# A change to a kernel

A Trainium2 kernel in Tile. Each change is traced through the code before it is run; then its result is given, and at the end why.

## The inputs

From the reference program:

~~~python
D_MODEL = 1024
BATCH = 1
SEQ = 2048
DEPTH = 1
D_MIX = D_MODEL
CONV_CH = D_MIX // 2
CONV_GROUPS = 8
CONV_WIDTH = 31
SB_HEADS = 8
SB_HEAD_DIM = 64
SB_WIDTH = SB_HEADS * SB_HEAD_DIM
Q_BLOCK = 128
D_FF = int(math.ceil((8 * D_MODEL / 3) / 256) * 256)
IN_COLS = 2 * CONV_CH + 3 * SB_WIDTH
EPS = 1e-6
kernel_name = "hymba_conformer_stickbreaking_sandwich"
_drawn_inputs = setup_inputs
def setup_inputs(seed: int = 0) -> dict:
    key = jax.random.key(seed)
    ks = jax.random.split(key, 16)
    nrm = jax.random.normal
    def gain(k, shape):
        return 1.0 + 0.05 * nrm(k, shape, jnp.float32)
    return {
        "x": nrm(ks[0], (BATCH, SEQ, D_MODEL), jnp.float32),
        "g_pre_mix": gain(ks[1], (DEPTH, D_MODEL)),
        "w_in": nrm(ks[2], (DEPTH, D_MODEL, IN_COLS), jnp.float32) * D_MODEL ** -0.5,
        "conv_w": nrm(ks[3], (DEPTH, CONV_WIDTH, 1, CONV_CH), jnp.float32) * CONV_WIDTH ** -0.5,
        "conv_b": 0.02 * nrm(ks[4], (DEPTH, CONV_CH), jnp.float32),
        "conv_ln_g": gain(ks[5], (DEPTH, CONV_CH)),
        "conv_ln_b": 0.02 * nrm(ks[6], (DEPTH, CONV_CH), jnp.float32),
        "attn_norm_g": gain(ks[7], (DEPTH, SB_HEADS, SB_HEAD_DIM)),
        "w_out": nrm(ks[8], (DEPTH, D_MIX, D_MODEL), jnp.float32) * D_MIX ** -0.5,
        "g_post_mix": gain(ks[9], (DEPTH, D_MODEL)),
        "g_pre_ffn": gain(ks[10], (DEPTH, D_MODEL)),
        "w_gate": nrm(ks[11], (DEPTH, D_MODEL, D_FF), jnp.float32) * D_MODEL ** -0.5,
        "w_up": nrm(ks[12], (DEPTH, D_MODEL, D_FF), jnp.float32) * D_MODEL ** -0.5,
        "w_down": nrm(ks[13], (DEPTH, D_FF, D_MODEL), jnp.float32) * D_FF ** -0.5,
        "g_post_ffn": gain(ks[14], (DEPTH, D_MODEL)),
    }
def setup_inputs(seed=0):
    import zlib
    import numpy as np
    out = dict(_drawn_inputs(seed))
    spreads = {}
    factors = {'conv_b': 3.474, 'conv_ln_b': 6.38}
    for name, (base, spread) in spreads.items():
        noise = np.random.default_rng([zlib.crc32(name.encode()), seed]).standard_normal(out[name].shape)
        drawn = base * np.exp(spread * noise) if base else spread * noise
        out[name] = __import__('jax').numpy.asarray(drawn.astype(out[name].dtype))
    for name, factor in factors.items():
        out[name] = (out[name] * factor).astype(out[name].dtype)
    return out
~~~

## The kernel

This version passes the check below. Parts that the changes do not touch are left out, as marked.

~~~python
from collections import Counter
from contextlib import ExitStack
from itertools import cycle
import concourse.bass as bass
import concourse.tile as tile
from concourse import mybir
from concourse.masks import make_identity
from concourse._compat import with_exitstack
F32 = mybir.dt.float32
F32R = mybir.dt.float32r
BF16 = mybir.dt.bfloat16
AF = mybir.ActivationFunctionType
ALU = mybir.AluOpType
AX = mybir.AxisListType
PSUM = bass.MemoryType.PSUM
DRAM = bass.MemoryType.DRAM
P = 128
S = 2048
D = 1024
KT = D // P
CH = 512
CB = CH // P
NH = 8
DH = 64
FF = 2816
NF = FF // P
G = 512
NG = S // G
TT = G // P
CW = 31
PAD = CW - 1
EPS = 1e-6
NEG = -1e30
NOM = 4
NA = 6
PLAN = (
# ... lines 37 to 69 left out
LATE = 1.14
LAG = 4
FOLD = 3
BACK = 5
class Side:
    def __init__(self, gen, scale=1.0):
        self.gen = gen
        self.scale = scale
        self.pos = 0.0
        self.wait = None
        self.over = False
    def step(self):
        if self.over or (self.wait is not None and not self.wait()):
            return False
        self.wait = None
        try:
            r = next(self.gen)
        except StopIteration:
            self.over = True
            return False
        if callable(r):
            self.wait = r
        else:
            self.pos += r * self.scale
        return True
    def reach(self, pos):
        while self.pos < pos and self.step():
            pass
# ... lines 98 to 111 left out
def layer_kernel(ctx: ExitStack, tc: tile.TileContext, x, xT, g_pre_mix, w_in, conv_w, conv_b, ln_g, ln_b,
                 attn_g, w_out, g_post_mix, g_pre_ffn, w_gate, w_up, w_down, g_post_ffn, out):
    nc = tc.nc
    cp = ctx.enter_context(tc.tile_pool(name="consts", bufs=1))
    dp = ctx.enter_context(tc.tile_pool(name="scratch", bufs=1, space=DRAM))
    wp = ctx.enter_context(tc.tile_pool(name="weights", bufs=2))
    rp = ctx.enter_context(tc.tile_pool(name="rows", bufs=3))
    sp = ctx.enter_context(tc.tile_pool(name="small", bufs=2))
    mm = ctx.enter_context(tc.tile_pool(name="mm", bufs=3, space=PSUM))
    idr = cp.tile([P, P], F32R, name="idr")
    id32 = idr.bitcast(F32)
    nhalf = cp.tile([P, 8], F32, name="nhalf")
    nc.gpsimd.memset(nhalf, -0.5)
    rstd1 = cp.tile([P, S // P], F32, name="rstd1")
    rstd2 = cp.tile([P, S // P], F32, name="rstd2")
    hd = [dp.tile([P, D], F32, name=f"hd{t}") for t in range(S // P)]
    waiting = []
    def const(pool, name, src, shape):
        t = pool.tile(shape, F32, name=name)
        waiting.append((t, src))
        return t
    def load_consts(n):
        for t, src in waiting[:n]:
            nc.sync.dma_start(t, src)
        del waiting[:n]
    gpm = const(cp, "gpm", g_pre_mix, [P, KT])
    def bank(name):
        return mm.tile([P, G], F32, tag="mm", name=name)
    def ev(name, dt=F32, n=G):
        return rp.tile([P, n], dt, tag="ev", name=name, bufs=4)
    def row(name):
        return rp.tile([P, D], F32, tag="row", name=name, bufs=4)
    def gain(src):
        t = rp.tile([P, D], F32, tag="gain", name="gain", bufs=1)
        nc.sync.dma_start(t, src.partition_broadcast(P))
        return t
    def rstd_of(dst, ss, n, tag="ms"):
        w = dst.shape[-1]
        m = sp.tile([P, 8], F32, tag=tag, name=tag, bufs=4)
        nc.gpsimd.tensor_scalar(m[:, 0:w], ss, 1.0 / n, EPS, ALU.mult, ALU.add)
        nc.gpsimd.tensor_tensor(dst, m[:, 0:w], nhalf[:, 0:w], ALU.pow)
    def rms_of(dst, src):
        ss = sp.tile([P, 1], F32, tag="ss", name="ss", bufs=4)
        nc.scalar.activation(ev("junk", BF16, D), src, AF.Square, accum_out=ss)
        rstd_of(dst, ss, D)
    kept = {}
    def load_w(w, dst=None):
        src, n = w
        H = wp.tile([P, D], F32R, tag="wH", name="wH", bufs=3) if dst is None else dst[0]
        L = wp.tile([P, D], F32R, tag="wL", name="wL", bufs=3) if dst is None else dst[1]
# ... lines 162 to 166 left out
        raw = wp.tile([P, D], F32, tag="raw", name="raw")
# ... lines 168 to 170 left out
        kept[key] = [dp.tile([P, D], F32, name=f"w{i}_{len(kept)}") for i in "HL"]
# ... lines 172 to 174 left out
    class Weights:
        def __init__(self, srcs, ahead=2):
            self.srcs = list(srcs)
            self.tiles = []
            self.n = 0
            self.ahead = ahead
        def next(self):
            while len(self.tiles) < min(self.n + 1 + self.ahead, len(self.srcs)):
                self.tiles.append(load_w(self.srcs[len(self.tiles)]))
            self.n += 1
            return self.tiles[self.n - 1]
    def split(ps, H, L):
        nc.scalar.activation(H, ps, AF.Copy)
        nc.vector.tensor_tensor(L, ps, H.bitcast(F32), ALU.subtract)
    def dense(pss, WH, WL, aH, aL):
        for k in range(KT):
            kc = slice(k * P, (k + 1) * P)
            for t, ps in enumerate(pss):
                nc.tensor.matmul(ps, WL[:, kc], aH[t](k), start=k == 0, stop=False)
            for t, ps in enumerate(pss):
                nc.tensor.matmul(ps, WH[:, kc], aH[t](k), start=False, stop=False)
            for t, ps in enumerate(pss):
                nc.tensor.matmul(ps, WH[:, kc], aL[t](k), start=False, stop=k == KT - 1)
    def to_col(rows, k, Hs, Ls, g, banks=bank):
        ps = banks("tps")
        for t in range(TT):
            nc.tensor.transpose(ps[:, t * P:(t + 1) * P], rows[t][:, k * P:(k + 1) * P], id32)
        H = Hs[k // 4][:, k % 4, :]
        nc.scalar.activation(H, ps, AF.Copy, scale=g[:, k:k + 1])
        nc.vector.scalar_tensor_tensor(Ls[k // 4][:, k % 4, :], ps, g[:, k:k + 1], H.bitcast(F32), ALU.mult,
                                       ALU.subtract)
    A = ExitStack()
    M = ExitStack()
    cm = M.enter_context(tc.tile_pool(name="mixed", bufs=1, side="right"))
    cc = ctx.enter_context(tc.tile_pool(name="mixconsts", bufs=1))
    xp = ctx.enter_context(tc.tile_pool(name="acts", bufs=1))
    C = ExitStack()
    fup = C.enter_context(tc.tile_pool(name="hidden", bufs=2))
    vp = C.enter_context(tc.tile_pool(name="conv", bufs=1))
    ap = A.enter_context(tc.tile_pool(name="attn", bufs=2))
    pp = A.enter_context(tc.tile_pool(name="psum", bufs=2, space=PSUM))
# ... lines 216 to 220 left out
    gpf = const(cc, "gpf", g_pre_ffn, [P, KT])
# ... lines 222 to 224 left out
    msk = cc.tile([P, P], F32, name="msk")
# ... lines 226 to 228 left out
    one = cc.tile([P, 1], F32, name="one")
    nc.gpsimd.memset(one, 1.0)
    gl = []
    for c in range(CB):
        t = vp.tile([P, PAD + G], F32, name=f"glu{c}")
# ... lines 234 to 238 left out
    for g in range(NG):
        for h in range(NH):
            qd[h, g] = dp.tile([2, DH, G], F32R, name=f"qd{h}_{g}")
            kd[h, g] = dp.tile([P, G], F32R, name=f"kd{h}_{g}")
        for p in range(CB):
            vd[p, g] = dp.tile([P, 2, G], F32R, name=f"vd{p}_{g}")
    done = set()
    def need(*what):
        return lambda: all(w in done for w in what)
    xs = {}
    rows = {}
    def scaled(T):
        r = row("xrow")
        nc.sync.dma_start(r, x[T * P:(T + 1) * P, :])
        rs = sp.tile([P, 1], F32, tag="rs", name="rs", bufs=4)
        rms_of(rs, r)
        nc.vector.tensor_scalar(r, r, rs, None, ALU.mult)
        rows[T] = r
    rbs = {}
    def stats(T):
        r = row("xrow")
        nc.sync.dma_start(r, x[T * P:(T + 1) * P, :])
        rms_of(rstd1[:, T:T + 1], r)
        done.add(("stats", T))
    def turned(T):
        g, kp = divmod(T, TT)
        if kp == 0:
# ... lines 266 to 270 left out
            rb = fup.tile([P, G], F32, tag="uH", name="rb")
# ... lines 272 to 278 left out
    def hscaled(T):
        assert ("h", T) in done
        r = row("hrow")
        nc.sync.dma_start(r, hd[T])
        nc.vector.tensor_scalar(r, r, rstd2[:, T:T + 1], None, ALU.mult)
        rows["h", T] = r
    def cols(rs, tiles, g, banks=bank):
        for k in range(KT):
            to_col(rs, k, *tiles, g, banks)
            yield 1
    def prep(g):
        xs[g] = xtiles()
        if g == 0:
            idle = cycle(("z", "at"))
            yield from cols([rows[t] for t in range(TT)], xs[g], gpm,
                            lambda name: pp.tile([P, G], F32, tag=next(idle), name=name))
            return
        Hs, Ls = xs[g]
        for k in range(KT):
            r = rows["x", g * TT + k // 2][:, k % 2, :]
            H = Hs[k // 4][:, k % 4, :]
# ... lines 300 to 303 left out
    def xtiles():
        Hs, Ls = [], []
        for hf in range(2):
            H = xp.tile([P, 4, G], F32R, tag="xH", name="xH", bufs=2)
            L = xp.tile([P, 4, G], F32R, tag="xL", name="xL", bufs=2)
            Hs.append(H)
            Ls.append(L)
        return Hs, Ls
    base = {"val": 0, "gate": CB, "q": 2 * CB, "k": 3 * CB, "v": 4 * CB}
    def inproj(g, order):
# ... lines 314 to 319 left out
        for kind, c in order:
# ... lines 321 to 336 left out
                def later(c=c, vs=vs):
                    pt = bank("vps").rearrange("p (t h d) -> p t h d", t=TT, h=2)
                    for t in range(TT):
                        nc.tensor.transpose(pt[:, t, :, :].rearrange("p h d -> p (h d)"), vs[:, t * P:(t + 1) * P],
                                            id32)
                    for h in range(2):
                        vt = ev("vt", F32R)
                        v4 = vt.rearrange("p (t l d) -> p t l d", t=TT, l=2)
                        split(pt[:, :, h, :], v4[:, :, 0, :], v4[:, :, 1, :])
                        nc.sync.dma_start(vd[c, g][:, h, :].bitcast(F32), vt.bitcast(F32))
                    done.add(("v", g, c))
            else:
                H = ev("qkH", F32R)
                L = ev("qkL", F32R)
# ... lines 351 to 365 left out
    def taps(g):
        if g > 0:
            yield need(("mix", g - 1))
        acc = vp.tile([P, CB, G], F32, tag="acc", name="acc", bufs=1)
# ... lines 370 to 381 left out
        for _ in range(LAG):
            yield 3
        yield from convnorm(g)
    def convnorm(g):
        acc = conv[g]
        for t in range(TT):
# ... lines 388 to 391 left out
            y = vp.tile([P, CH], F32, tag="cy", name="cy", bufs=1)
            nc.scalar.activation(y, ps, AF.Copy)
            st = sp.tile([P, 6], F32, tag="st", name="st")
            nc.vector.bn_stats(st, y)
            mv = sp.tile([P, 3], F32, tag="mv", name="mv")
# ... lines 397 to 400 left out
            s = vp.tile([P, CH], F32, tag="cs", name="cs", bufs=1)
# ... lines 402 to 411 left out
    def mix(g, tiles=None):
        yield need(("conv", g), ("attn", g))
        Hs, Ls = xtiles() if tiles is None else tiles()
        mc[g] = (Hs, Ls)
        for k in range(KT):
            m = conv[g][:, k, :] if k < CB else ma[g, k - CB]
            H = Hs[k // CB][:, k % CB, :]
            nc.scalar.activation(H, m, AF.Copy)
            nc.vector.tensor_tensor(Ls[k // CB][:, k % CB, :], m, H.bitcast(F32), ALU.subtract)
        done.add(("mix", g))
        yield 1
    ma = {}
    pinned = [False]
    def attn(g):
        heads = {}
        def begin(h):
            QH = ap.tile([P, G], F32R, tag="QH", name="QH")
            QL = ap.tile([P, G], F32R, tag="QL", name="QL")
            for i in range(2):
                hp = slice(i * DH, (i + 1) * DH)
                nc.sync.dma_start(QH[hp, :].bitcast(F32), qd[h, g][0].bitcast(F32))
                nc.sync.dma_start(QL[hp, :].bitcast(F32), qd[h, g][1].bitcast(F32))
            return dict(QH=QH, QL=QL, prev=[one] * TT, o=None)
        def fetch(h, c):
            K = ap.tile([P, G], F32R, tag="K", name="K")
            V = ap.tile([P, G], F32R, tag="V", name="V")
            nc.sync.dma_start(K.bitcast(F32), kd[h, c].bitcast(F32))
            nc.sync.dma_start(V.bitcast(F32), vd[h // 2, c][:, h % 2, :].bitcast(F32))
            return dict(h=h, c=c, K=K, V=V, A=[])
        def scores(u, j):
# ... lines 442 to 444 left out
            K = u["K"]
            z = pp.tile([P, G], F32, tag="z", name="z")
            js = slice(j * P, (j + 1) * P)
            mz = nc.tensor.matmul(z[:, 0:w], hd_["QL"][:, js], K[:, 0:w], start=True, stop=False)
            if pinned[0]:
                tc.keep_in_program_order(mz)
            nc.tensor.matmul(z[:, 0:w], hd_["QH"][:, js], K[:, 0:w], start=False, stop=True)
            if diag:
                nc.vector.tensor_tensor(z[:, w - P:w], z[:, w - P:w], msk, ALU.add)
            om = ap.tile([P, G + 1], F32, tag="om", name="om", bufs=NOM)
            nc.gpsimd.tensor_copy(om[:, G:G + 1], hd_["prev"][j])
            nc.scalar.activation(om[:, G - w:G], z[:, 0:w], AF.Sigmoid, scale=-0.125)
            a = ap.tile([P, G], F32, tag="A", name="A", bufs=NA)
            nc.scalar.activation(a[:, 0:w], z[:, 0:w], AF.Sigmoid, scale=0.125)
            r = om[:, G - w:G + 1][:, ::-1]
            nc.vector.tensor_tensor_scan(r, r, r, one, ALU.mult, ALU.bypass)
            nc.gpsimd.tensor_tensor(a[:, 0:w], a[:, 0:w], om[:, G - w + 1:G + 1], ALU.mult)
            pv = sp.tile([P, 1], F32, tag="pv", name="pv", bufs=8)
            nc.gpsimd.tensor_copy(pv, om[:, G - w:G - w + 1])
            hd_["prev"][j] = pv
            u["A"].append(a)
            return w
        def values(u, b):
            hd_ = heads[u["h"]]
            diag = u["c"] == g
            if hd_["o"] is None:
                hd_["o"] = pp.tile([P, G], F32, tag="o", name="o", bufs=1)
            o = hd_["o"]
            q0 = b * P if diag else 0
            pt = pp.tile([P, G], F32, tag="at", name="at")
            for j in range(q0 // P, TT):
                nc.tensor.transpose(pt[:, j * P:(j + 1) * P], u["A"][j][:, b * P:(b + 1) * P], id32)
            TH = ap.tile([P, G], F32R, tag="TH", name="TH")
            TL = ap.tile([P, G], F32R, tag="TL", name="TL")
            split(pt[:, q0:G], TH[:, q0:G], TL[:, q0:G])
            vb = u["V"][:, b * P:(b + 1) * P]
            nc.tensor.matmul(o[:, q0:G], vb, TH[:, q0:G], start=diag and b == 0, stop=False)
            nc.tensor.matmul(o[:, q0:G], vb, TL[:, q0:G], start=False, stop=u["c"] == 0 and b == TT - 1)
            return G - q0
        pair = {}
        def fold_halves(h):
            p = h // 2
            if h % 2 == 0:
                ot = ap.tile([P, TT, 2, DH], F32, tag="ot", name="ot", bufs=1)
# ... lines 489 to 491 left out
            pf = pp.tile([P, TT, 2, DH], F32, tag="at", name="pf")
            for j in range(TT):
                nc.tensor.transpose(pf[:, j, :, :].rearrange("p l d -> p (l d)"), oT[:, j * P:(j + 1) * P], id32)
            nc.vector.tensor_reduce(ot[:, :, h % 2, :], pf.rearrange("p t l d -> p t d l"), AX.X, ALU.add)
            if h % 2 == 1:
                o3 = ot.rearrange("p t h d -> p (t h) d")
                sq = ap.tile([P, 2 * TT, DH], F32, tag="oT", name="sq", bufs=1)
                nc.scalar.activation(sq, o3, AF.Square)
                ss = sp.tile([P, 2, 8], F32, tag="ss8", name="ss8")
                nc.vector.tensor_reduce(ss[:, 0, :], sq, AX.X, ALU.add)
                rstd_of(ss[:, 1, :], ss[:, 0, :], DH, "msa")
                nc.vector.tensor_tensor(o3, o3, ss[:, 1, :].unsqueeze(2).to_broadcast([P, 2 * TT, DH]), ALU.mult)
        def back(h):
            p = h // 2
            ot = pair[p]
            pt = pp.tile([P, G], F32, tag="at", name="po")
            for j in range(TT):
                nc.tensor.transpose(pt[:, j * P:(j + 1) * P], ot[:, j, :, :].rearrange("p h d -> p (h d)"), id32)
            m = cm.tile([P, G], F32, tag=f"ma{p}", name="ma", bufs=2)
            nc.scalar.activation(m, pt, AF.Copy, scale=ag[:, p:p + 1])
            ma[g, p] = m
        units = [(h, c) for h in range(NH) for c in range(g, -1, -1)]
        last = None
        later = []
        for n in range(len(units) + 1):
            u = None
            if n < len(units):
                h, c = units[n]
                if c == g:
                    yield need(("q", g, h // 2), ("k", g, h // 2), ("v", g, h // 2))
                    heads[h] = begin(h)
                u = fetch(h, c)
            for i in range(TT):
                w = 0
                if u is not None:
                    w += scores(u, i)
                if last is not None:
                    w += values(last, i)
                later = [(k - 1, fn, a) for k, fn, a in later]
                while later and later[0][0] <= 0:
                    _, fn, a = later.pop(0)
                    if fn is back and g > 1:
                        yield need(("mix", g - 2))
                    fn(a)
                yield w
            if last is not None and last["c"] == 0:
                h = last["h"]
                oT = ap.tile([P, G], F32, tag="oT", name="oT", bufs=1)
                nc.scalar.activation(oT, heads[h]["o"], AF.Copy)
                heads[h]["oT"] = oT
                later.append((FOLD, fold_halves, h))
                if h % 2:
                    later.append((BACK, back, h))
            last = u
        for _, fn, a in later:
            if fn is back and g > 1:
                yield need(("mix", g - 2))
            fn(a)
        done.add(("attn", g))
    ys = {}
    def outproj(g, rows_):
        Hs, Ls = mc[g]
        wts = Weights([(w_out, n) for n in range(KT)])
        for e in range(2):
            es = slice(e * G, (e + 1) * G)
            for kp in range(CB):
                WH, WL = wts.next()
                for t in range(TT):
                    us = slice(t * P, (t + 1) * P)
                    ps = bank("ops")
                    for i in range(2):
                        k = 2 * kp + i
                        H, L = (h[k // CB][:, k % CB, us] for h in (Hs, Ls))
                        wc = slice(i * G, (i + 1) * G)
                        nc.tensor.matmul(ps, L, WH[:, wc], start=i == 0, stop=False)
                        nc.tensor.matmul(ps, H, WH[:, wc], start=False, stop=False)
                        nc.tensor.matmul(ps, H, WL[:, wc], start=False, stop=i == 1)
                    if kp == 0:
                        nc.scalar.activation(rows_[t][:, es], ps, AF.Copy)
                    else:
                        nc.vector.tensor_tensor(rows_[t][:, es], ps, rows_[t][:, es], ALU.add)
                yield 1
        ys[g] = rows_
        done.add(("out", g))
    def big():
        t = [cm.tile([P, 2, D], F32, tag="big", name="big", bufs=2) for _ in range(2)]
        return [t[i // 2][:, i % 2, :] for i in range(TT)]
    gpo = []
    def residual(T, keep=False):
        g, t = divmod(T, TT)
        if t == 0:
            gpo.append(gain(g_post_mix))
        y = ys[g][t]
        r = [ev("xr2") for _ in range(2)]
        for e in range(2):
            nc.sync.dma_start(r[e], x[T * P:(T + 1) * P, e * G:(e + 1) * G])
        rs = sp.tile([P, 1], F32, tag="rs", name="rs", bufs=4)
        rms_of(rs, y)
        nc.vector.scalar_tensor_tensor(y, y, rs, gpo[-1], ALU.mult, ALU.mult)
        for e in range(2):
            es = slice(e * G, (e + 1) * G)
            nc.gpsimd.tensor_tensor(y[:, es], y[:, es], r[e], ALU.add)
        nc.sync.dma_start(hd[T], y)
        rms_of(rstd2[:, T:T + 1], y)
        done.add(("h", T))
        if keep:
            nc.scalar.activation(y, y, AF.Copy, scale=rstd2[:, T:T + 1])
            rows["h", T] = y
    def ffn(g0, NT, fx, acc, up, banks, og_=lambda: ev("og"), junk_=lambda: ev("junk", BF16), more=None, rows_=None):
        two = more is not None
        pairs = not two
        HT = NT * TT
        aH = [lambda k, t=t: fx[t][0][k // 4][:, k % 4, :] for t in range(NT)]
        aL = [lambda k, t=t: fx[t][1][k // 4][:, k % 4, :] for t in range(NT)]
        srcs = []
        for f in range(NF):
            if pairs:
                srcs += [(w_gate, f), (w_up, f)] + ([(w_down, f - 1), (w_down, f)] if f % 2 else [])
            else:
                srcs += [(w_gate, f)] + ([(w_down, f - 1)] if 0 < f < NF - 1 else []) + [(w_up, f)]
        wts = Weights(srcs + ([] if pairs else [(w_down, NF - 2)]))
        def down(parts, f, tts):
            end = f + len(parts) == NF
            def block(ps, i, tt, e):
                uH, uL, WH, WL_ = parts[i]
                us = slice(tt * P, (tt + 1) * P)
                es = slice(e * G, (e + 1) * G)
                nc.tensor.matmul(ps, uL[:, us], WH[:, es], start=i == 0, stop=False)
                nc.tensor.matmul(ps, uH[:, us], WH[:, es], start=False, stop=False)
                nc.tensor.matmul(ps, uH[:, us], WL_[:, es], start=False, stop=i == len(parts) - 1)
            first = {}
            if len(parts) > 1:
                for tt, e in [(tt, e) for tt in tts for e in range(2)][:3]:
                    first[tt, e] = bank("dps")
                    block(first[tt, e], 0, tt, e)
            for tt in tts:
                ss = sp.tile([P, 2], F32, tag="ss2", name="ss2", bufs=4) if end else None
                og = []
                for e in range(2):
                    es = slice(e * G, (e + 1) * G)
                    begun = (tt, e) in first
                    ps = first[tt, e] if begun else bank("dps")
                    for i in range(begun, len(parts)):
                        block(ps, i, tt, e)
                    if f == 0:
                        nc.vector.tensor_copy(acc[tt][:, es], ps)
                    else:
                        nc.vector.tensor_tensor(acc[tt][:, es], ps, acc[tt][:, es], ALU.add)
                    if end:
                        og.append(tail(tt, e, ss))
                if end:
                    finish(tt, ss, og)
                yield 1
        gm = [None]
        held = {}
        def tail(tt, e, ss):
            if gm[0] is None:
                gm[0] = gain(g_post_ffn)
            es = slice(e * G, (e + 1) * G)
            nc.scalar.activation(junk_(), acc[tt][:, es], AF.Square, scale=D ** -0.5, accum_out=ss[:, e:e + 1])
            og = og_()
            eng = nc.vector if two and tt % 2 and e else nc.gpsimd
            eng.tensor_tensor(og, acc[tt][:, es], gm[0][:, es], ALU.mult)
            return og
        def finish(tt, ss, og):
            T = g0 * TT + tt
            if tt in held:
                r = held[tt]
            else:
                r = row("hr2")
                nc.sync.dma_start(r, hd[T])
            ms = sp.tile([P, 1], F32, tag="msf", name="msf", bufs=4)
            nc.gpsimd.tensor_scalar(ms, ss[:, 0:1], ss[:, 1:2], EPS, ALU.add, ALU.add)
            rs = sp.tile([P, 1], F32, tag="rs", name="rs", bufs=4)
            nc.gpsimd.tensor_tensor(rs, ms, nhalf[:, 0:1], ALU.pow)
            for e in range(2):
                es = slice(e * G, (e + 1) * G)
                nc.vector.scalar_tensor_tensor(r[:, es], og[e], rs, r[:, es], ALU.mult, ALU.add)
            nc.sync.dma_start(out[T * P:(T + 1) * P, :], r)
        def gate(ts, W):
            pg = [banks("pg") for _ in ts]
            dense(pg, *W, [aH[t] for t in ts], [aL[t] for t in ts])
            ss = []
            for ps in pg:
                s = ev("s")
                nc.scalar.activation(s, ps, AF.Sigmoid)
                nc.vector.tensor_tensor(s, s, ps, ALU.mult)
                ss.append(s)
            return ss
        def times_up(ts, W, ss, uH, uL):
            pu = [banks("pu") for _ in ts]
            dense(pu, *W, [aH[t] for t in ts], [aL[t] for t in ts])
            for t, s, ps in zip(ts, ss, pu):
                tc_ = slice(t * G, (t + 1) * G)
                nc.vector.tensor_tensor(s, s, ps, ALU.mult)
                nc.scalar.activation(uH[:, tc_], s, AF.Copy)
                nc.vector.tensor_tensor(uL[:, tc_], s, uH[:, tc_].bitcast(F32), ALU.subtract)
        def hidden():
            return [up.tile([P, NT * G], F32R, tag=n, name=n) for n in ("uH", "uL")]
        groups = list(range(NT))
        tiles = list(range(HT))
        u = None
        if pairs:
            for f in range(0, NF, 2):
                us = []
                for _ in range(2):
                    ss = gate(groups, wts.next())
                    yield 2
                    us.append(hidden())
                    times_up(groups, wts.next(), ss, *us[-1])
                    yield 2
                yield from down([(*u, *wts.next()) for u in us], f, tiles)
            return
        for f in range(NF - 1):
            ss = gate(groups, wts.next())
            if u is not None:
                yield from down([(*u, *wts.next())], f - 1, tiles)
            Wu = wts.next()
            u = hidden()
            times_up(groups, Wu, ss, *u)
            yield 1
        Wg, Wu, Wd = wts.next(), wts.next(), wts.next()
        Wl = load_w((w_down, NF - 1), more)
        v = hidden()
        parts = [(*u, *Wd), (*v, *Wl)]
        ss = gate([0], Wg)
        times_up([0], Wu, ss, *v)
        for t in range(1, NT):
            ss = gate([t], Wg)
            if t == NT - 1:
                for i, r in enumerate(rows_()):
                    held[HT - TT + i] = r
                    nc.sync.dma_start(r, hd[g0 * TT + HT - TT + i])
            yield from down(parts, NF - 2, tiles[(t - 1) * TT:t * TT])
            times_up([t], Wu, ss, *v)
        yield from down(parts, NF - 2, tiles[-TT:])
    fx = {}
    def ffn_in(g):
        fx[g] = xtiles()
        yield from cols([rows["h", g * TT + t] for t in range(TT)], fx[g], gpf)
    gate_bank = [bank]
    def ffn_early(g):
        acc = big()
        pinned[0] = True
        yield from ffn(g, 1, [fx[g]], acc, fup, lambda name: gate_bank[0](name))
        pinned[0] = False
    qkv = [(kind, c) for c in range(CB) for kind in ("q", "k", "v")]
    gv = [(kind, c) for c in range(CB) for kind in ("gate", "val")]
    def chain(gens):
        for gen in gens:
            yield from gen
    attn_s = Side(chain(attn(g) for g in range(NG)), 1.26e-3)
    taps_s = Side(chain(taps(g) for g in range(NG)))
    fns = {"prep": (prep, 8), "qkv": (lambda g: inproj(g, qkv), 12), "gv": (lambda g: inproj(g, gv), 8),
           "out": (lambda g: outproj(g, big()), 8), "mix": (mix, 1), "fprep": (ffn_in, 8), "ffn": (ffn_early, 6 * NF)}
    quick = {"scaled": scaled, "stats": stats, "turned": turned, "hscaled": hscaled, "residual": residual}
    a_pos = t_pos = 0.0
    last = None
    parts = Counter(e[:2] for e in PLAN)
    gens = {}
    for name, g, da, dt, *mid in PLAN:
        fn, total = fns[name]
        if (name, g) not in gens:
            gens[name, g] = fn(g), Counter()
        gen, count = gens[name, g]
        count["part"] += 1
        quota = total / parts[name, g] if count["part"] < parts[name, g] else 1e9
        a_pos += da
        t_pos += dt
        todo = []
        for what, q, first, every in mid:
            todo += [(first + every * t, quick[what], q * TT + t) for t in range(TT)]
        def due(n):
            while todo and n >= todo[0][0]:
                _, f_, q = todo.pop(0)
                f_(q)
        due(0)
        load_consts(1)
        n = 0
        main = beside(gen, total / parts[name, g], [(attn_s, a_pos), (taps_s, t_pos)])
        for r in main:
            n += r
            due(n)
            if name != "prep":
                load_consts(9)
            if attn_s.over and taps_s.over:
                last = gen
                break
            if n >= quota:
                break
        due(1e9)
        if last is not None:
            assert (name, g) == ("ffn", 1)
            break
    assert last is not None
    A.close()
    with ExitStack() as E:
        ep = E.enter_context(tc.tile_pool(name="late", bufs=1, reuse_waits="tile"))
        fb = E.enter_context(tc.tile_pool(name="fpsum", bufs=5, space=PSUM, reuse_waits="tile"))
        gate_bank[0] = lambda name: fb.tile([P, G], F32, tag="gu", name=name)
        F = ExitStack()
        er = F.enter_context(tc.tile_pool(name="laterows", bufs=1, reuse_waits="tile"))
        def late():
            return tuple([ep.tile([P, 4, G], F32R, tag=f"late{n}{i}", name=f"late{n}{i}") for i in range(2)]
                         for n in "HL")
        f2 = []
        def finish_mixer():
            yield from mix(NG - 1, late)
            yield from outproj(NG - 1, [er.tile([P, D], F32, name=f"y{t}") for t in range(TT)])
            for t in range(TT):
                hscaled((NG - 2) * TT + t)
                residual((NG - 1) * TT + t, True)
                yield 1
            f2.append(late())
            yield from cols([rows["h", (NG - 2) * TT + t] for t in range(TT)], f2[0], gpf)
        side = Side(finish_mixer())
        for r in last:
            side.reach(side.pos + r / 2 * LATE)
        while side.step():
            pass
        M.close()
        f3 = xtiles()
        for _ in cols([rows["h", (NG - 1) * TT + t] for t in range(TT)], f3, gpf):
            pass
        F.close()
        fo = ctx.enter_context(tc.tile_pool(name="ffnacc", bufs=1, side="right", reuse_waits="tile"))
        fu = E.enter_context(tc.tile_pool(name="ffnu", bufs=2, reuse_waits="tile"))
        acc = [fo.tile([P, D], F32, name=f"facc{t}") for t in range(2 * TT)]
        spare = cycle([t[:, 0:G] for t in gl] + [vp.tile([P, CH], F32, tag=n, name=n, bufs=1) for n in ("cy", "cs")])
        more = vp.tile([P, 2, D], F32R, tag="acc", name="more", bufs=1)
        def hrows():
            ts = [ep.tile([P, 2, D], F32, tag=f"lateH{i}", name="hrows") for i in range(2)]
            return [ts[i // 2][:, i % 2, :] for i in range(TT)]
        junk = fup.tile([P, G], F32, tag="uH", name="junk")
        for _ in ffn(NG - 2, 2, [f2[0], f3], acc, fu, gate_bank[0], lambda: next(spare),
                     lambda: junk, (more[:, 0, :], more[:, 1, :]), hrows):
            pass
    C.close()
def _layout(inputs):
    import numpy as np
    a = {k: np.asarray(v) for k, v in inputs.items()}
    def cols(w):
        w = w.reshape(KT, P, -1, P)
        return np.ascontiguousarray(w.transpose(2, 1, 0, 3)).reshape(-1, P, D)
    def halves(w):
        w = w.reshape(CB, 2, P, 2, G)
        return np.ascontiguousarray(w.transpose(3, 0, 2, 1, 4)).reshape(-1, P, D)
    def part(v):
        return np.ascontiguousarray(v.reshape(-1, P).T)
    return [
        ("x", a["x"].reshape(S, D)),
        ("xT", np.ascontiguousarray(a["x"].reshape(NG, G, CB, 2, P).transpose(0, 2, 4, 3, 1))),
        ("g_pre_mix", part(a["g_pre_mix"])),
        ("w_in", cols(a["w_in"])),
        ("conv_w", np.ascontiguousarray(a["conv_w"].reshape(CW, CB, P).transpose(2, 1, 0))),
        ("conv_b", part(a["conv_b"])),
        ("conv_ln_g", a["conv_ln_g"].reshape(CH)),
        ("conv_ln_b", a["conv_ln_b"].reshape(CH)),
        ("attn_norm_g", part(a["attn_norm_g"])),
        ("w_out", halves(a["w_out"])),
        ("g_post_mix", a["g_post_mix"].reshape(D)),
        ("g_pre_ffn", part(a["g_pre_ffn"])),
        ("w_gate", cols(a["w_gate"])),
        ("w_up", cols(a["w_up"])),
        ("w_down", a["w_down"].reshape(NF, P, D)),
        ("g_post_ffn", a["g_post_ffn"].reshape(D)),
    ]
def kernel(**inputs):
    import numpy as _np
    import concourse.bacc as _bacc
    import concourse.tile as _tile
    from concourse import mybir as _mybir
    from concourse.bass_utils import run_bass_kernel_spmd as _run
    nc = _bacc.Bacc("TRN2", target_bir_lowering=False, num_devices=1)
    arrays, args = {}, []
    for name, a in _layout(inputs):
        a = _np.ascontiguousarray(a)
        arrays[f"in_{name}_dram"] = a
        args.append(nc.dram_tensor(f"in_{name}_dram", a.shape, _mybir.dt.from_np(a.dtype), kind="ExternalInput").ap())
    args.append(nc.dram_tensor("out_0_dram", (S, D), _mybir.dt.float32, kind="ExternalOutput").ap())
    with _tile.TileContext(nc, schedule_with_timeline_sim=True) as tc:
        layer_kernel(tc, *args)
    r = _run(nc, [arrays], core_ids=[0])
    return r.results[0]["out_0_dram"].reshape(1, S, D)
~~~

## The check

Each version is built for the chip and then run in the instruction-level simulator with its race detector on. The run must end, and the outputs must be finite and agree with the reference within bounds. A version can fail by a data race, a semaphore race, a deadlock, NaN or inf, wrong values, a read of memory that it has not written, or a refusal by the build. The simulator fills memory that was never written with NaN and refuses most reads of bytes that still belong to an earlier tile. Tile gives a tile its slot at its first write; tiles of one tag take their slots in the order in which the code first writes them, while other ready work may be reordered; a deadlock over slots is found when the kernel is built. The race detector takes semaphore waits and drains, with what follows from them, as order. Queue order serves between TensorE's matmuls and transposes, except in the row-tile case below; on another engine it does not order a compute instruction's write after an earlier compute instruction's read, whatever the distance. It also counts as data races, when nothing orders them, two engines on one PSUM bank and 32-partition quadrant, reads included; two matmuls from different row tiles of one tiling mode into one bank and quadrant; and two Pool instructions in which different Q7 cores both read or both write the same 16 partitions, the cores being counted from each operand's start partition. A wait on an engine's compute instruction covers its earlier compute instructions. Most reads of SBUF or PSUM bytes last written under another tensor's name are refused, padding included.

## Change 1, to the kernel above

~~~diff
--- before.py
+++ after.py
@@ -735,6 +735,247 @@
         pinned[0] = True
         yield from ffn(g, 1, [fx[g]], acc, fup, lambda name: gate_bank[0](name))
         pinned[0] = False
+    HF = NF // 2
+    add, sub, mult = ALU.add, ALU.subtract, ALU.mult
+    def two(t):
+        return t[:, 0:G], t[:, G:2 * G]
+    def four(t):
+        return [t[:, i, :] for i in range(4)]
+    def f32(t):
+        return t.bitcast(F32)
+    def ffn_pair(g0, fa, rb, R, E, F, ep, fb):
+        def gu(name):
+            return fb.tile([P, G], F32, tag="gu", name=name)
+        free = [t[:, 0:G] for t in gl] + [vp.tile([P, CH], F32, tag=n, name=n, bufs=1) for n in ("cy", "cs")]
+        free += [fup.tile([P, G], F32, tag=n, name=n) for n in ("uH", "uL") for _ in range(2)]
+        free += [ev("t") for _ in range(4)]
+        every = cycle(free)
+        xt = xtiles()
+        r4 = [R.tile([P, 4, G], F32R, tag=f"t{i}", name=f"t{i}") for i in range(4)]
+        B = {1: (fa[0][0], fa[1][0]), 2: (fa[0][1], fa[1][1]), 3: (xt[0][1], xt[1][1]), 5: (xt[0][0], xt[1][0]),
+             6: (r4[0], r4[1]), 7: (r4[2], r4[3])}
+        def turn(rows_, k, ps):
+            for t in range(TT):
+                nc.tensor.transpose(ps[:, t * P:(t + 1) * P], rows_[t][:, k * P:(k + 1) * P], id32)
+            return ps
+        def halves(n, k, t, eng):
+            H, L = B[n][0][:, k, :], B[n][1][:, k, :]
+            nc.scalar.activation(H, t, AF.Copy)
+            eng.tensor_tensor(L, t, f32(H), sub)
+        for k in range(4):
+            lo, hi = gpf[:, k:k + 1], gpf[:, k + 4:k + 5]
+            p12, p22 = turn(rb, k, bank("b12")), turn(rb, k + 4, gu("b22"))
+            t1, b22, t2, t3 = (next(every) for _ in range(4))
+            nc.scalar.activation(b22, p22, AF.Copy, scale=hi)
+            nc.vector.scalar_tensor_tensor(t1, p12, lo, f32(B[1][0][:, k, :]), mult, sub)
+            nc.vector.scalar_tensor_tensor(t3, p12, lo, b22, mult, sub)
+            nc.gpsimd.tensor_tensor(t1, t1, f32(B[1][1][:, k, :]), sub)
+            nc.gpsimd.tensor_tensor(t2, b22, t1, sub)
+            halves(6, k, t2, nc.gpsimd)
+            halves(5, k, t1, nc.vector)
+            halves(7, k, t3, nc.vector)
+            halves(3, k, b22, nc.vector)
+        F.close()
+        E4 = E.enter_context(tc.tile_pool(name="ffnt4", bufs=1, reuse_waits="tile"))
+        B[4] = tuple(E4.tile([P, 4, G], F32R, tag=f"t4{n}", name=f"t4{n}") for n in "HL")
+        for k in range(4):
+            t4, l4 = next(every), next(every)
+            nc.gpsimd.tensor_tensor(t4, f32(B[2][0][:, k, :]), f32(B[6][0][:, k, :]), sub)
+            nc.vector.tensor_tensor(l4, f32(B[2][1][:, k, :]), f32(B[6][1][:, k, :]), sub)
+            nc.vector.tensor_tensor(t4, t4, l4, add)
+            halves(4, k, t4, nc.vector)
+        wide = [rp.tile([P, D], dt, tag="row", name="wide", bufs=4) for dt in (F32, F32, F32R, F32R)]
+        more = vp.tile([P, 2, D], F32R, tag="acc", name="more", bufs=1)
+        raws = cycle([wp.tile([P, D], F32, tag="raw", name="raw") for _ in range(2)])
+        sums_ = cycle(wide[0:2])
+        wHs = [wp.tile([P, D], F32R, tag="wH", name="wH", bufs=3) for _ in range(3)] + wide[2:3]
+        wLs = [wp.tile([P, D], F32R, tag="wL", name="wL", bufs=3) for _ in range(3)] + wide[3:4]
+        w65, wide3 = (wHs[3], wLs[3]), cycle(zip(wHs[:3], wLs[:3]))
+        w22 = cycle([more[:, 0, :], more[:, 1, :]])
+        tmp, cs_, gs, us = cycle(free[0:3]), cycle(free[3:5]), cycle(free[5:10]), cycle(free[10:14])
+        def weights(w, j, A):
+            r1, r2 = next(raws), next(raws)
+            nc.sync.dma_start(r1, w[j])
+            nc.sync.dma_start(r2, w[j + HF])
+            (a11, a12), (a21, a22) = two(r1), two(r2)
+            H, L = next(wide3)
+            nc.scalar.activation(H, r1, AF.Copy)
+            nc.vector.tensor_tensor(L, r1, f32(H), sub)
+            A[1], A[2] = zip(two(H), two(L))
+            A[4] = two(next(w22))
+            nc.scalar.activation(A[4][0], a22, AF.Copy)
+            nc.vector.tensor_tensor(A[4][1], a22, f32(A[4][0]), sub)
+            fs = next(sums_), next(sums_)
+            (s2, s1), (s3, s4) = two(fs[0]), two(fs[1])
+            nc.gpsimd.tensor_tensor(s1, a21, a22, add)
+            nc.gpsimd.tensor_tensor(s2, s1, a11, sub)
+            nc.gpsimd.tensor_tensor(s3, a21, a11, sub)
+            nc.gpsimd.tensor_tensor(s4, a12, s2, sub)
+            for f, ms in zip(fs, ((6, 5), (7, 3))):
+                yield
+                H, L = w65 if ms == (6, 5) else next(wide3)
+                nc.scalar.activation(H, f, AF.Copy)
+                nc.gpsimd.tensor_tensor(L, f, f32(H), sub)
+                A[ms[0]], A[ms[1]] = zip(two(H), two(L))
+        def matmul(ps, a, b, **flags):
+            nc.tensor.matmul(ps, a, b, skip_group_check=True, **flags)
+        def product(ps, n, A, start):
+            (AH, AL), (BH, BL) = A[n], B[n]
+            for k in range(4):
+                kc = slice(k * P, (k + 1) * P)
+                matmul(ps, AL[:, kc], BH[:, k, :], start=start and k == 0, stop=False)
+                matmul(ps, AH[:, kc], BH[:, k, :], start=False, stop=False)
+                matmul(ps, AH[:, kc], BL[:, k, :], start=False, stop=k == 3)
+        def seven(A, new, out, ahead):
+            def plus(ring, ps, t):
+                c = next(ring)
+                nc.vector.tensor_tensor(c, ps, t, add)
+                return c
+            b1, b2, b3 = new("p1"), new("p2"), new("p3")
+            next(ahead, None)
+            product(b1, 1, A, True)
+            s1 = next(tmp)
+            nc.scalar.activation(s1, b1, AF.Copy)
+            product(b2, 6, A, True)
+            u2 = plus(tmp, b2, s1)
+            product(b3, 5, A, True)
+            next(ahead, None)
+            product(b2, 7, A, False)
+            u3 = plus(tmp, b2, s1)
+            out((2, 2), plus(cs_, b3, u3))
+            product(b1, 2, A, False)
+            out((1, 1), b1)
+            next(ahead, None)
+            product(b3, 3, A, False)
+            out((1, 2), plus(cs_, b3, u2))
+            product(b2, 4, A, False)
+            out((2, 1), plus(cs_, b2, s1))
+        wd, ud = {}, {}
+        def keep(to, what, j, ts):
+            for n, t in ts.items():
+                to[n, j] = dp.tile([P, G], F32, name=f"{what}{n}_{j}")
+                nc.sync.dma_start(to[n, j], t)
+        def down_weights(j):
+            r1, r2 = next(raws), next(raws)
+            nc.sync.dma_start(r1, w_down[j])
+            nc.sync.dma_start(r2, w_down[j + HF])
+            (b11, b12), (b21, b22) = two(r1), two(r2)
+            t1, t2, t3, t4 = (next(us) for _ in range(4))
+            nc.gpsimd.tensor_tensor(t1, b12, b11, sub)
+            nc.gpsimd.tensor_tensor(t2, b22, t1, sub)
+            nc.gpsimd.tensor_tensor(t3, b12, b22, sub)
+            nc.gpsimd.tensor_tensor(t4, b21, t2, sub)
+            keep(wd, "wd", j, {5: t1, 6: t2, 7: t3, 4: t4})
+            for n, (i, e) in {1: (j, 0), 2: (j + HF, 0), 3: (j + HF, 1)}.items():
+                wd[n, j] = w_down[i][:, e * G:(e + 1) * G]
+        def down_hidden(j, u):
+            a11, a12, a21, a22 = u[1, 1], u[2, 1], u[1, 2], u[2, 2]
+            s1, s2, s3, s4 = (next(us) for _ in range(4))
+            nc.vector.tensor_tensor(s1, a21, a22, add)
+            nc.vector.tensor_tensor(s2, s1, a11, sub)
+            nc.vector.tensor_tensor(s3, a21, a11, sub)
+            nc.vector.tensor_tensor(s4, a12, s2, sub)
+            keep(ud, "ud", j, {1: a11, 2: a12, 4: a22, 5: s1, 6: s2, 7: s3, 3: s4})
+        order = [(w, j) for j in range(HF) for w in (w_gate, w_up)]
+        u = {}
+        def gated(at, c):
+            s = next(gs)
+            nc.scalar.activation(s, c, AF.Sigmoid)
+            nc.vector.tensor_tensor(s, c, s, mult)
+            u[at] = s
+        def times_up(at, c):
+            nc.vector.tensor_tensor(u[at], c, u[at], mult)
+        A = {}
+        for _ in weights(*order[0], A):
+            pass
+        for n, (w, j) in enumerate(order):
+            A1 = {}
+            ahead = weights(*order[n + 1], A1) if n + 1 < len(order) else iter(())
+            if w is w_gate:
+                seven(A, bank, gated, ahead)
+                down_weights(j)
+            else:
+                seven(A, gu, times_up, ahead)
+                down_hidden(j, u)
+            A = A1
+        def again(n, dt=F32):
+            ts = {1: [(ep, "lateH0"), (ep, "lateL0")], 2: [(ep, "lateH1"), (ep, "lateL1")],
+                  3: [(xp, "xH"), (xp, "xL")], 5: [(xp, "xH"), (xp, "xL")],
+                  4: [(E4, "t4H"), (E4, "t4L")], 6: [(R, "t0"), (R, "t1")], 7: [(R, "t2"), (R, "t3")]}[n]
+            return [pool.tile([P, 4, G], dt, tag=tag, name=f"{tag}b", bufs=2 if pool is xp else 1) for pool, tag in ts]
+        raw_, hl, x5, x3 = again(1), again(6, F32R), again(5, F32R), again(3)
+        wr, ur = (cycle(four(t)) for t in raw_)
+        wHr, wLr, uHr, uLr = (cycle(four(t)) for t in (*hl, *x5))
+        c11, s1s, u2s, u3s = (four(t) for t in (*again(7), *again(2)))
+        hrows = [t[:, i:i + 2, :].rearrange("p a t -> p (a t)") for t in (*x3, *again(4)) for i in (0, 2)]
+        gm = gain(g_post_ffn)
+        junk = next(every)
+        def fetch(n, j):
+            w, t = next(wr), next(ur)
+            nc.sync.dma_start(w, wd[n, j])
+            nc.sync.dma_start(t, ud[n, j])
+            WH, WL, UH, UL = (next(r) for r in (wHr, wLr, uHr, uLr))
+            nc.scalar.activation(WH, w, AF.Copy)
+            nc.gpsimd.tensor_tensor(WL, w, f32(WH), sub)
+            nc.scalar.activation(UH, t, AF.Copy)
+            nc.vector.tensor_tensor(UL, t, f32(UH), sub)
+            return WH, WL, UH, UL
+        sums = sp.tile([P, 2, 8], F32, tag="ss8", name="sums")
+        def squares(T, e, c):
+            q = T - g0 * TT
+            nc.scalar.activation(junk, c, AF.Square, scale=D ** -0.5, accum_out=sums[:, e, q:q + 1])
+            nc.gpsimd.tensor_tensor(c, c, gm[:, e * G:(e + 1) * G], mult)
+        def finish(T, r, cs):
+            nc.sync.dma_start(r, hd[T])
+            q = T - g0 * TT
+            ms = sp.tile([P, 1], F32, tag="msf", name="msf", bufs=4)
+            nc.gpsimd.tensor_scalar(ms, sums[:, 0, q:q + 1], sums[:, 1, q:q + 1], EPS, add, add)
+            rs = sp.tile([P, 1], F32, tag="rs", name="rs", bufs=4)
+            nc.gpsimd.tensor_tensor(rs, ms, nhalf[:, 0:1], ALU.pow)
+            for e in range(2):
+                es = slice(e * G, (e + 1) * G)
+                nc.vector.scalar_tensor_tensor(r[:, es], cs[e], rs, r[:, es], mult, add)
+            nc.sync.dma_start(out[T * P:(T + 1) * P, :], r)
+        slots = [(n, j) for n in (1, 2, 6, 7, 4, 5, 3) for j in range(HF)]
+        got = []
+        jobs = []
+        TA, TB = g0 * TT, (g0 + 1) * TT
+        pss = None
+        for i, (n, j) in enumerate(slots):
+            while len(got) < min(i + 4, len(slots)):
+                got.append(fetch(*slots[len(got)]))
+            if j == 0 and n in (1, 6, 5):
+                pss = [bank("dps") if n == 6 and t < 3 else gu("dps") for t in range(TT)]
+            WH, WL, UH, UL = got[i]
+            for t, ps in enumerate(pss):
+                tc_ = slice(t * P, (t + 1) * P)
+                matmul(ps, UL[:, tc_], WH, start=j == 0 and n in (1, 6, 5), stop=False)
+                matmul(ps, UH[:, tc_], WH, start=False, stop=False)
+                matmul(ps, UH[:, tc_], WL, start=False, stop=j == HF - 1)
+            if j == HF - 1:
+                for t, ps in enumerate(pss):
+                    if n == 1:
+                        nc.scalar.activation(s1s[t], ps, AF.Copy)
+                    elif n == 2:
+                        nc.scalar.activation(c11[t], ps, AF.Copy)
+                        jobs.append((squares, TA + t, 0, c11[t]))
+                    elif n in (6, 7):
+                        nc.vector.tensor_tensor((u2s if n == 6 else u3s)[t], ps, s1s[t], add)
+                    elif n == 4:
+                        nc.vector.tensor_tensor(s1s[t], ps, s1s[t], add)
+                        jobs.append((squares, TB + t, 0, s1s[t]))
+                    elif n == 5:
+                        nc.vector.tensor_tensor(u3s[t], ps, u3s[t], add)
+                        jobs.append((squares, TB + t, 1, u3s[t]))
+                        jobs.append((finish, TB + t, hrows[t], (s1s[t], u3s[t])))
+                    else:
+                        nc.vector.tensor_tensor(u2s[t], ps, u2s[t], add)
+                        squares(TA + t, 1, u2s[t])
+                        finish(TA + t, hrows[TT + t], (c11[t], u2s[t]))
+            elif jobs:
+                fn, *args = jobs.pop(0)
+                fn(*args)
+        assert not jobs
     qkv = [(kind, c) for c in range(CB) for kind in ("q", "k", "v")]
     gv = [(kind, c) for c in range(CB) for kind in ("gate", "val")]
     def chain(gens):
@@ -810,22 +1051,8 @@
         while side.step():
             pass
         M.close()
-        f3 = xtiles()
-        for _ in cols([rows["h", (NG - 1) * TT + t] for t in range(TT)], f3, gpf):
-            pass
-        F.close()
-        fo = ctx.enter_context(tc.tile_pool(name="ffnacc", bufs=1, side="right", reuse_waits="tile"))
-        fu = E.enter_context(tc.tile_pool(name="ffnu", bufs=2, reuse_waits="tile"))
-        acc = [fo.tile([P, D], F32, name=f"facc{t}") for t in range(2 * TT)]
-        spare = cycle([t[:, 0:G] for t in gl] + [vp.tile([P, CH], F32, tag=n, name=n, bufs=1) for n in ("cy", "cs")])
-        more = vp.tile([P, 2, D], F32R, tag="acc", name="more", bufs=1)
-        def hrows():
-            ts = [ep.tile([P, 2, D], F32, tag=f"lateH{i}", name="hrows") for i in range(2)]
-            return [ts[i // 2][:, i % 2, :] for i in range(TT)]
-        junk = fup.tile([P, G], F32, tag="uH", name="junk")
-        for _ in ffn(NG - 2, 2, [f2[0], f3], acc, fu, gate_bank[0], lambda: next(spare),
-                     lambda: junk, (more[:, 0, :], more[:, 1, :]), hrows):
-            pass
+        R = ctx.enter_context(tc.tile_pool(name="ffnt", bufs=1, side="right", reuse_waits="tile"))
+        ffn_pair(NG - 2, f2[0], [rows["h", (NG - 1) * TT + t] for t in range(TT)], R, E, F, ep, fb)
     C.close()
 def _layout(inputs):
     import numpy as np
~~~

### Trace

1. Hunks.
 - Hunk 1 adds `ffn_pair` and its helpers. It is a Winograd seven-product feed-forward for token groups 2 and 3. It uses tags `xH/xL`, `row`, `raw`, `wH/wL`, `acc`, `cy`, `cs`, `uH/uL`, `ev`, `ss8`, `msf`, `rs`, `gain`, `lateH0..L1`, new tags `t0..t3` in pool R and `t4H/t4L` in E4, PSUM tags `mm` and `gu`, and DRAM tiles `wd*` and `ud*`.
 - Hunk 2 removes `f3`, `F.close()`, pools `fo` and `fu`, the `facc` tiles and the second `ffn` call. It opens R on the right and calls `ffn_pair`.

2. Is there space? M held `ma` (4 tags x 2 x 2 KiB) plus `big` (2 x 8 KiB) = 32 KiB on the right, and R holds 4 x 8 KiB = 32 KiB. The pool of `y` rows is 4 x 4 KiB = 16 KiB, and E4 takes 2 x 8 KiB = 16 KiB after `F.close()`. The removed `fu` was also 16 KiB, and `fo` 32. No growth. PSUM is 3 `mm` banks and 5 `gu` banks, 8 in all.

3. Is the gate/up algebra right? Let a11 = w[j] k 0-3, a12 = w[j] k 4-7, a21 and a22 the same of w[j+11]; B11 = `fa[0][0]`, B21 = `fa[0][1]`, B12 and B22 from `rb`. The first loop gives t1 = B12-B11, t2 = B22-t1, t3 = B12-B22; the E4 loop gives t4 = B21-t2 from the H and L halves. Weights give s1 = a21+a22, s2 = s1-a11, s3 = a21-a11, s4 = a12-s2. s3 and t3 are both negated, so product 7 keeps its sign. Products: 1 = a11B11, 2 = a12B21, 3 = s4B22, 4 = a22t4, 5 = s1t1, 6 = s2t2, 7 = s3t3.
 In `seven`, b1 is 1, then 1+2 = C11. b2 is 6, then 6+7, then 6+7+4; adding s1 gives u2, u3 and C21. b3 is 5, giving C22 = 5+u3, then 5+3+u2 = C12. All four are right.

4. Do the continued sums hold in PSUM? `product(b2, 7, A, False)` starts no group. The Trainium skill's PSUM page says a matmul without the first flag adds where the bit is set, and that engine reads leave the bits alone. Each of b1..b3 has its own bank, and no other start reaches it in between. The read between products is a Tile dependency on the same tile.

5. Weight rings, `order` n = 0, 1, 2. `wide3` has 3 pairs, and each `weights` takes two: n=0 takes 0 (products 1, 2) and 1 (7, 3); n=1 takes 2 and 0; n=2 takes 1 and 2. Is slot 0 overwritten while product 2 of n=0 needs it? The generator's third `next(ahead, None)` comes after `product(b1, 2, A, False)`, so no. `w65` is rewritten at the second `next`, after products 6 and 5. `w22` alternates between two halves of `more`; n and n+1 differ. `sums_` for n+1 is rewritten at the first `next`, after n's generator is exhausted. At the last, n=21, `ahead` is an empty iterator. The halves: `(s2, s1)` pairs with `(6, 5)`, `(s3, s4)` with `(7, 3)`. Consistent.

6. Scratch rings. `free` has 4 gl + cy + cs + 4 of uH/uL + 4 ev = 14 entries. `tmp` has 3 for s1, u2, u3. `cs_` has 2 for C22, C12, C21; C21 reuses C22's buffer after `out((2, 2), ...)` has consumed it in program order. `gs` has 5 and a gate takes 4; u[at] lives through `down_hidden(j, u)`, before the next gate's takes. `us` has 4, filled once by `down_weights` and once by `down_hidden`, each stored by `keep` before reuse. Tile draws the write-after-read waits.
 In the first loop at k=1, t2 and t3 are the two uH tiles, and t3 is written before t2. Could the inverted order block? Slots come at the first write, and both fit once the finished early `ffn` releases its holders. Likewise the 4 `ev`, 3 `wH`, 2 `raw` and 4 `row` tiles equal their `bufs`, and no later tile of these tags is made.

7. Pool and Vector operands. The PSUM inputs p12, p22 and the banks go only to `nc.scalar` and `nc.vector`. `scalar_tensor_tensor(t1, p12, lo, ...)` has one PSUM tensor; the other is SBUF. Pool operands t1, t2, s1..s4 and the L halves are SBUF. `gated` for (1,1) has `c` in PSUM and `s` in SBUF. Legal. The FP32R products have both operands written by instructions with an F32R output.

8. Down algebra. ud: 1 = a11 (tokens A, f j), 2 = a12 = u[2,1], 4 = a22, 5 = s1, 6 = s2, 7 = s3, 3 = s4. wd: 1 = w_down[j] left, 2 = w_down[j+11] left, 3 = w_down[j+11] right, 5 = t1, 6 = t2, 7 = b12-b22, 4 = b21-t2. They match the seven products. Every `wd[n, j]` and `ud[n, j]` is stored for j 0..10 before `slots` reads it.
 The slots run n = 1, 2 | 6, 7, 4 | 5, 3, with a start only at j == 0 of 1, 6, 5. Results: c11 = 1+2; u2s = 6+s1; u3s = 6+7+s1; s1s = C21; u3s += 5 = C22; u2s += 5+3 = C12. The `squares` calls are (A, 0), (B, 0), (B, 1), (A, 1): correct halves.

9. Banks in down. n=1 takes 4 gu, n=6 takes 3 mm and 1 gu, n=5 takes 4 gu. The first four are released after n=2's copies, so 1 + 4 = 5 fit.

10. Prefetch ring. At slot i, fetches reach i+3; ring index (i+3)%4 belonged to slot i-1, whose matmuls precede in program order. At i=0 slots 0..3 fill it; at the end (i=76) nothing more is fetched.

11. Reused tags in `again`. lateH0b/lateL0b follow B[1], t0b/t1b follow B[6], t2b/t3b follow B[7], lateH1b/lateL1b follow B[2], xH/xL follow B[5] and B[3], t4Hb/t4Lb follow B[4]. All B tiles have their last read in the last `seven`, ahead of the new first writes, so no slot cycle forms. Are `hrows` written before being read? `finish` loads all 1024 columns from `hd[T]`, which `residual` wrote, and then adds.

12. Jobs. n=2 queues 4, popped in n=6's first ten slots. n=4 queues 4, popped in n=5. n=5 queues 8, popped in n=3's ten, each `squares` before its `finish`. `assert not jobs` holds. `sums[:, e, q]` has q 0..7 in width 8, and each cell is written before its `finish`.

13. Does closing F free `y` too early? `turn(rb, ...)` for k 0..3 covers columns k and k+4 before `F.close()`. `residual` ended earlier, when `side` was drained. E4's writes wait tile by tile.

14. `skip_group_check=True` is a builder keyword whose handling is not shown; a refusal there cannot be derived. Parts of `load_w`, `convnorm` and `taps` are left out, but their tile uses end before this code. Accuracy: the high/low split stays on every operand and one Winograd level adds only a few rounding steps.

15. Weighing: no step yields a fault. The riskiest new access is the rewrite of a `wide3` pair while its products run, closed by the third `next(ahead, None)` standing after `product(b1, 2, A, False)`. The forecast is a pass, with residual doubt about the builder's view of the reused pools.

Verdict before the run: it passes the check (chance of passing: 80 in 100).

### Result

The version passed the check. It also gave the right result on a Trainium2 chip.

## Why change 1 passed

A near version deadlocked:

~~~text
DeadlockException: Deadlock detected!
Tile hr2_19587 (needed by I-19588, InstDMACopy from kernel.py::662) is waiting for a slot of tag 'row' of pool 'rows' (bufs=4); all of that tag's slots are held by hrow_19237, hrow_19280, hrow_19321, hrow_19378.
Tile gain_22728 (needed by I-22729, InstDMACopy from kernel.py::146) is waiting for a slot of tag 'gain' (without tag= or offset=, a tile's tag is its name) of pool 'rows' (bufs=1); all of that tag's slots are held by gain_19573.
Tile junk_19642 (needed by I-19643, InstActivation from kernel.py::651) is waiting for a slot of tag 'ev' of pool 'rows' (bufs=4); all of that tag's slots are held by og_19577, og_19585, og_19610, og_19622.
[cut]
~~~

From that version to this one (the hunks that bear on the fault; 7 others are left out):

~~~diff
--- before.py
+++ after.py
@@ -744,5 +744,5 @@
     def f32(t):
         return t.bitcast(F32)
-    def ffn_pair(g0, ra, rb, fa, R, E, F, fb):
+    def ffn_pair(g0, fa, rb, R, E, F, ep, fb):
         def gu(name):
             return fb.tile([P, G], F32, tag="gu", name=name)
@@ -765,65 +765,67 @@
         for k in range(4):
             lo, hi = gpf[:, k:k + 1], gpf[:, k + 4:k + 5]
-            p11, p12, p22 = turn(ra, k, gu("b11")), turn(rb, k, bank("b12")), turn(rb, k + 4, gu("b22"))
-            b11, t1, b22, t2, t3 = (next(every) for _ in range(5))
-            nc.scalar.activation(b11, p11, AF.Copy, scale=lo)
+            p12, p22 = turn(rb, k, bank("b12")), turn(rb, k + 4, gu("b22"))
+            t1, b22, t2, t3 = (next(every) for _ in range(4))
             nc.scalar.activation(b22, p22, AF.Copy, scale=hi)
-            nc.vector.scalar_tensor_tensor(t1, p12, lo, b11, mult, sub)
+            nc.vector.scalar_tensor_tensor(t1, p12, lo, f32(B[1][0][:, k, :]), mult, sub)
             nc.vector.scalar_tensor_tensor(t3, p12, lo, b22, mult, sub)
+            nc.gpsimd.tensor_tensor(t1, t1, f32(B[1][1][:, k, :]), sub)
             nc.gpsimd.tensor_tensor(t2, b22, t1, sub)
             halves(6, k, t2, nc.gpsimd)
             halves(5, k, t1, nc.vector)
             halves(7, k, t3, nc.vector)
-            halves(3, k, b22, nc.gpsimd)
+            halves(3, k, b22, nc.vector)
         F.close()
         E4 = E.enter_context(tc.tile_pool(name="ffnt4", bufs=1, reuse_waits="tile"))
-        B[4] = tuple(E4.tile([P, 4, G], F32R, name=f"t4{n}") for n in "HL")
+        B[4] = tuple(E4.tile([P, 4, G], F32R, tag=f"t4{n}", name=f"t4{n}") for n in "HL")
         for k in range(4):
-            p21 = turn(ra, k + 4, gu("b21"))
-            t4 = next(every)
-            nc.vector.scalar_tensor_tensor(t4, p21, gpf[:, k + 4:k + 5], f32(B[6][0][:, k, :]), mult, sub)
-            nc.vector.tensor_tensor(t4, t4, f32(B[6][1][:, k, :]), sub)
+            t4, l4 = next(every), next(every)
+            nc.gpsimd.tensor_tensor(t4, f32(B[2][0][:, k, :]), f32(B[6][0][:, k, :]), sub)
+            nc.vector.tensor_tensor(l4, f32(B[2][1][:, k, :]), f32(B[6][1][:, k, :]), sub)
+            nc.vector.tensor_tensor(t4, t4, l4, add)
             halves(4, k, t4, nc.vector)
-        wide = [rp.tile([P, D], F32R, tag="row", name="wide", bufs=4) for _ in range(4)]
+        wide = [rp.tile([P, D], dt, tag="row", name="wide", bufs=4) for dt in (F32, F32, F32R, F32R)]
         more = vp.tile([P, 2, D], F32R, tag="acc", name="more", bufs=1)
         raws = cycle([wp.tile([P, D], F32, tag="raw", name="raw") for _ in range(2)])
-        whs = cycle([wp.tile([P, D], F32R, tag="wH", name="wH", bufs=3) for _ in range(3)] + wide[0:2])
-        wls = cycle([wp.tile([P, D], F32R, tag="wL", name="wL", bufs=3) for _ in range(3)] + wide[2:4])
+        sums_ = cycle(wide[0:2])
+        wHs = [wp.tile([P, D], F32R, tag="wH", name="wH", bufs=3) for _ in range(3)] + wide[2:3]
+        wLs = [wp.tile([P, D], F32R, tag="wL", name="wL", bufs=3) for _ in range(3)] + wide[3:4]
+        w65, wide3 = (wHs[3], wLs[3]), cycle(zip(wHs[:3], wLs[:3]))
         w22 = cycle([more[:, 0, :], more[:, 1, :]])
         tmp, cs_, gs, us = cycle(free[0:3]), cycle(free[3:5]), cycle(free[5:10]), cycle(free[10:14])
-        def weights(w, j):
+        def weights(w, j, A):
             r1, r2 = next(raws), next(raws)
             nc.sync.dma_start(r1, w[j])
             nc.sync.dma_start(r2, w[j + HF])
             (a11, a12), (a21, a22) = two(r1), two(r2)
-            H, L = next(whs), next(wls)
+            H, L = next(wide3)
             nc.scalar.activation(H, r1, AF.Copy)
             nc.vector.tensor_tensor(L, r1, f32(H), sub)
-            A = {1: (two(H)[0], two(L)[0]), 2: (two(H)[1], two(L)[1])}
-            L1, L2 = next(wls), next(wls)
-            (s2, s1), (s3, s4) = two(f32(L1)), two(f32(L2))
+            A[1], A[2] = zip(two(H), two(L))
+            A[4] = two(next(w22))
+            nc.scalar.activation(A[4][0], a22, AF.Copy)
+            nc.vector.tensor_tensor(A[4][1], a22, f32(A[4][0]), sub)
+            fs = next(sums_), next(sums_)
+            (s2, s1), (s3, s4) = two(fs[0]), two(fs[1])
             nc.gpsimd.tensor_tensor(s1, a21, a22, add)
             nc.gpsimd.tensor_tensor(s2, s1, a11, sub)
             nc.gpsimd.tensor_tensor(s3, a21, a11, sub)
             nc.gpsimd.tensor_tensor(s4, a12, s2, sub)
-            for Ln, ms in ((L1, (6, 5)), (L2, (7, 3))):
-                Hn = next(whs)
-                nc.scalar.activation(Hn, f32(Ln), AF.Copy)
-                nc.gpsimd.tensor_tensor(Ln, f32(Ln), f32(Hn), sub)
-                for i, m in enumerate(ms):
-                    A[m] = two(Hn)[i], two(Ln)[i]
-            H, L = two(next(w22))
-            nc.scalar.activation(H, a22, AF.Copy)
-            nc.vector.tensor_tensor(L, a22, f32(H), sub)
-            A[4] = H, L
-            return A
+            for f, ms in zip(fs, ((6, 5), (7, 3))):
+                yield
+                H, L = w65 if ms == (6, 5) else next(wide3)
+                nc.scalar.activation(H, f, AF.Copy)
+                nc.gpsimd.tensor_tensor(L, f, f32(H), sub)
+                A[ms[0]], A[ms[1]] = zip(two(H), two(L))
+        def matmul(ps, a, b, **flags):
+            nc.tensor.matmul(ps, a, b, skip_group_check=True, **flags)
         def product(ps, n, A, start):
             (AH, AL), (BH, BL) = A[n], B[n]
             for k in range(4):
                 kc = slice(k * P, (k + 1) * P)
-                nc.tensor.matmul(ps, AL[:, kc], BH[:, k, :], start=start and k == 0, stop=False)
-                nc.tensor.matmul(ps, AH[:, kc], BH[:, k, :], start=False, stop=False)
-                nc.tensor.matmul(ps, AH[:, kc], BL[:, k, :], start=False, stop=k == 3)
-        def seven(A, new, out):
+                matmul(ps, AL[:, kc], BH[:, k, :], start=start and k == 0, stop=False)
+                matmul(ps, AH[:, kc], BH[:, k, :], start=False, stop=False)
+                matmul(ps, AH[:, kc], BL[:, k, :], start=False, stop=k == 3)
+        def seven(A, new, out, ahead):
             def plus(ring, ps, t):
                 c = next(ring)
@@ -1042,6 +1053,5 @@
         M.close()
         R = ctx.enter_context(tc.tile_pool(name="ffnt", bufs=1, side="right", reuse_waits="tile"))
-        ffn_pair(NG - 2, [rows["h", (NG - 2) * TT + t] for t in range(TT)],
-                 [rows["h", (NG - 1) * TT + t] for t in range(TT)], f2[0], R, E, F, fb)
+        ffn_pair(NG - 2, f2[0], [rows["h", (NG - 1) * TT + t] for t in range(TT)], R, E, F, ep, fb)
     C.close()
 def _layout(inputs):
~~~

The tightest place is tag `row` of pool `rows`, with `bufs=4`. `hscaled` fills it with four `hrow` tiles in `finish_mixer`, beside the still running early `ffn`, whose `finish` takes `row("hr2")` from the same tag. The passing version's last readers of those tiles are the transposes of `cols([rows["h", (NG - 2) * TT + t] for t in range(TT)], f2[0], gpf)`. These feed `late` tiles and need nothing from `ffn_pair`, so the slots come free. `ffn_pair` then takes group 2 from `fa`: `f32(B[1][0][:, k, :])` and `f32(B[2][0][:, k, :])`. Its `rb` rows are `y` tiles of another pool.

The near version passed the `hrow` tiles in as `ra` and read them by `turn(ra, k, gu("b11"))` and `turn(ra, k + 4, gu("b21"))`. The message shows `hr2_19587` waiting for `row`, held by four `hrow` tiles, and `junk_19642` waiting for `ev`, held by four `og`. Those `og` are freed only by `finish` calls, each of which needs an `hr2`. `ffn_pair`'s own scratch includes `ev("t")`, which queues behind that `junk`, so the `ra` reads likely cannot drain; the message, cut, does not print that last link. `gain_22728` waits on the same stalled tail. The rule that first writes take slots in code order is Tile's. The build gave no program, so no chip ran the near version.

The trace in hindsight. Step 6 came nearest: it compared counts, "4 `row` tiles equal their `bufs`", and let the "finished early `ffn`" release its holders. It did not ask who holds `row` while that `ffn` finishes: the four `hrow` tiles, and whether their last reader stands before `ffn_pair`. The pass was therefore reached without closing the risk that broke the near version; step 15 ranked the `wide3` rewrite as riskiest instead. The algebra and counts of steps 3, 5, 6, 8, 10 and 12 recount correctly: 14 ring entries, 77 slots, and each job list emptied within ten slots. The result settles step 14's doubt about `skip_group_check` and the space in step 2. Step 14's left-out lines decided nothing.

To carry over. When a change makes a later phase read tiles that an earlier phase loaded, check whether work still to finish in the earlier phase takes slots of the same tag, and whether the later reads wait on that work's own scratch tiles.
